# Recalibrated engine costs in the build-time pacing model, and the start condition of the state scans

A Trainium2 kernel in Tile, reviewed for correctness before it was run.

## The reference

~~~python
import math
import jax, jax.numpy as jnp
from jax import lax
import numpy as np
D_MODEL = 1024
BATCH = 1
SEQ = 2048
DEPTH = 1
GRID_W = 64
CTX_LEN = 256
D_MIX = D_MODEL
F_WIDTH = D_MIX // 4
N_FGROUPS = 4
FGROUP_DIM = F_WIDTH // N_FGROUPS
SSD_WIDTH = D_MIX - F_WIDTH
SSD_HEAD_DIM = 64
SSD_HEADS = SSD_WIDTH // SSD_HEAD_DIM
SSD_GROUPS = 4
HEADS_PER_GROUP = SSD_HEADS // SSD_GROUPS
D_STATE = 128
BC_WIDTH = SSD_GROUPS * D_STATE
CONV_DIM = SSD_WIDTH + 2 * BC_WIDTH
D_CONV = 7
CHUNK = 128
XBC_OFF = F_WIDTH + SSD_WIDTH
IN_WIDTH = XBC_OFF + CONV_DIM + 2 * SSD_HEADS
D_FF = -(-8 * D_MODEL // (3 * 256)) * 256
N_MOD = 6
EPS = 1e-6
kernel_name = 'fourier_ssd_hybrid_prefix_block'
def rms_norm(x, g):
    xf = x.astype(jnp.float32)
    y = xf * lax.rsqrt(jnp.mean(xf * xf, axis=-1, keepdims=True) + EPS)
    return (y * g.astype(jnp.float32)).astype(x.dtype)
def modulate(h, shift, scale):
    return h * (1 + scale) + shift
def conv_rows(u, w, bias, rows, row_len):
    b, L, ch = u.shape
    half = D_CONV // 2
    up = jnp.pad(u.reshape(b, rows, row_len, ch), ((0, 0), (0, 0), (half, half), (0, 0)))
    out = bias
    for k in range(D_CONV):
        out = out + up[:, :, k:k + row_len, :] * w[:, k]
    return out.reshape(b, L, ch)
def fourier_mix(u):
    b, L, _ = u.shape
    ug = u.reshape(b, L, N_FGROUPS, FGROUP_DIM).astype(jnp.float32)
    yf = jnp.fft.fft2(ug, axes=(1, 3), norm='ortho').real
    return yf.reshape(b, L, F_WIDTH).astype(u.dtype)
def ssd_scan(xdt, dA, Bm, Cm, h0, with_output):
    b, L = xdt.shape[:2]
    nc = L // CHUNK
    xq = xdt.reshape(b, nc, CHUNK, SSD_GROUPS, HEADS_PER_GROUP, SSD_HEAD_DIM)
    aq = dA.reshape(b, nc, CHUNK, SSD_GROUPS, HEADS_PER_GROUP)
    Bq = Bm.reshape(b, nc, CHUNK, SSD_GROUPS, D_STATE)
    Cq = Cm.reshape(b, nc, CHUNK, SSD_GROUPS, D_STATE)
    a_cs = jnp.cumsum(aq, axis=2)
    a_end = a_cs[:, :, -1]
    st = jnp.einsum('bcsgn,bcsgr,bcsgrp->bcgrpn', Bq, jnp.exp(a_end[:, :, None] - a_cs), xq)
    def step(h, inp):
        s_c, a_c = inp
        return jnp.exp(a_c)[..., None, None] * h + s_c, h
    h_fin, h_in = lax.scan(step, h0, (jnp.moveaxis(st, 1, 0), jnp.moveaxis(a_end, 1, 0)))
    if not with_output:
        return None, h_fin
    h_in = jnp.moveaxis(h_in, 0, 1)
    seg = a_cs[:, :, :, None] - a_cs[:, :, None]
    lower = jnp.tril(jnp.ones((CHUNK, CHUNK), dtype=bool))[:, :, None, None]
    decay = jnp.exp(jnp.where(lower, seg, -jnp.inf))
    scores = jnp.einsum('bcqgn,bcsgn->bcqsg', Cq, Bq)
    y_diag = jnp.einsum('bcqsg,bcqsgr,bcsgrp->bcqgrp', scores, decay, xq)
    y_off = jnp.einsum('bcqgn,bcgrpn,bcqgr->bcqgrp', Cq, h_in, jnp.exp(a_cs))
    return (y_diag + y_off).reshape(b, L, SSD_HEADS, SSD_HEAD_DIM), h_fin
def ssd_direction(xs, Bm, Cm, dt_raw, dt_bias, a_log, h0, with_output):
    b, L, _ = xs.shape
    dt = jax.nn.softplus(dt_raw.astype(jnp.float32) + dt_bias.astype(jnp.float32))
    dA = dt * -jnp.exp(a_log.astype(jnp.float32))
    xdt = xs.reshape(b, L, SSD_HEADS, SSD_HEAD_DIM) * dt[..., None]
    return ssd_scan(xdt, dA, Bm.reshape(b, L, SSD_GROUPS, D_STATE),
                    Cm.reshape(b, L, SSD_GROUPS, D_STATE), h0, with_output)
def ssd_bidir(xs, Bm, Cm, dt_raw, dt_bias, a_log, h0_fwd, h0_bwd, with_output):
    flip = lambda t: jnp.flip(t, axis=1)
    y_f, h_f = ssd_direction(xs, Bm, Cm, dt_raw[..., :SSD_HEADS], dt_bias[0], a_log[0], h0_fwd, with_output)
    y_b, h_b = ssd_direction(flip(xs), flip(Bm), flip(Cm), flip(dt_raw[..., SSD_HEADS:]),
                             dt_bias[1], a_log[1], h0_bwd, with_output)
    y = y_f + flip(y_b) if with_output else None
    return y, h_f, h_b
def mixer_inputs(h, w_in, conv_w, conv_b, rows, row_len, full):
    p = h @ (w_in if full else w_in[:, XBC_OFF:])
    if full:
        u_f, z, rest = p[..., :F_WIDTH], p[..., F_WIDTH:XBC_OFF], p[..., XBC_OFF:]
    else:
        u_f, z, rest = None, None, p
    xbc = jax.nn.silu(conv_rows(rest[..., :CONV_DIM], conv_w, conv_b, rows, row_len))
    dt_raw = rest[..., CONV_DIM:]
    xs = xbc[..., :SSD_WIDTH]
    Bm = xbc[..., SSD_WIDTH:SSD_WIDTH + BC_WIDTH]
    Cm = xbc[..., SSD_WIDTH + BC_WIDTH:]
    return u_f, z, xs, Bm, Cm, dt_raw
def mixer_output(u_f, z, xs, y, d_skip, g_ssd, w_out):
    b, L, _ = xs.shape
    y = y + xs.reshape(b, L, SSD_HEADS, SSD_HEAD_DIM) * d_skip[:, None]
    y = y.reshape(b, L, SSD_WIDTH).astype(xs.dtype)
    y = rms_norm(y * jax.nn.silu(z), g_ssd)
    return jnp.concatenate([fourier_mix(u_f), y], axis=-1) @ w_out
def swiglu(h, w_gate, w_up, w_down):
    return (jax.nn.silu(h @ w_gate) * (h @ w_up)) @ w_down
def setup_inputs(seed: int = 0) -> dict:
    key = jax.random.key(seed)
    ks = jax.random.split(key, 24)
    nrm = lambda k, shape, fan_in: jax.random.normal(k, shape, jnp.float32) * fan_in ** -0.5
    gain = lambda k, n: 1.0 + 0.05 * jax.random.normal(k, (DEPTH, n), jnp.float32)
    dt0 = jnp.exp(jax.random.uniform(ks[10], (DEPTH, 2, SSD_HEADS), jnp.float32)
                  * (math.log(0.1) - math.log(0.001)) + math.log(0.001))
    return {
        'x': jax.random.normal(ks[0], (BATCH, SEQ, D_MODEL), jnp.float32),
        'c': jax.random.normal(ks[1], (BATCH, D_MODEL), jnp.float32),
        'ctx': jax.random.normal(ks[2], (BATCH, CTX_LEN, D_MODEL), jnp.float32),
        'c_ctx': jax.random.normal(ks[3], (D_MODEL,), jnp.float32),
        'w_ada': nrm(ks[4], (DEPTH, D_MODEL, N_MOD * D_MODEL), D_MODEL),
        'b_ada': 0.01 * jax.random.normal(ks[5], (DEPTH, N_MOD * D_MODEL), jnp.float32),
        'g_pre_mix': gain(ks[6], D_MODEL),
        'g_post_mix': gain(ks[7], D_MODEL),
        'g_pre_ffn': gain(ks[8], D_MODEL),
        'g_post_ffn': gain(ks[9], D_MODEL),
        'w_in': nrm(ks[11], (DEPTH, D_MODEL, IN_WIDTH), D_MODEL),
        'conv_w': nrm(ks[12], (DEPTH, CONV_DIM, D_CONV), D_CONV),
        'conv_b': 0.01 * jax.random.normal(ks[13], (DEPTH, CONV_DIM), jnp.float32),
        'dt_bias': dt0 + jnp.log(-jnp.expm1(-dt0)),
        'a_log': jnp.log(jax.random.uniform(ks[14], (DEPTH, 2, SSD_HEADS), jnp.float32, 1.0, 16.0)),
        'd_skip': 1.0 + 0.1 * jax.random.normal(ks[15], (DEPTH, SSD_HEADS), jnp.float32),
        'g_ssd': gain(ks[16], SSD_WIDTH),
        'w_out': nrm(ks[17], (DEPTH, D_MIX, D_MODEL), D_MIX),
        'w_gate': nrm(ks[18], (DEPTH, D_MODEL, D_FF), D_MODEL),
        'w_up': nrm(ks[19], (DEPTH, D_MODEL, D_FF), D_MODEL),
        'w_down': nrm(ks[20], (DEPTH, D_FF, D_MODEL), D_FF),
    }
def reference(x, c, ctx, c_ctx, w_ada, b_ada, g_pre_mix, g_post_mix, g_pre_ffn, g_post_ffn,
              w_in, conv_w, conv_b, dt_bias, a_log, d_skip, g_ssd, w_out, w_gate, w_up, w_down):
    b = x.shape[0]
    rows = x.shape[1] // GRID_W
    ctx_len = ctx.shape[1]
    h0 = jnp.zeros((b, SSD_GROUPS, HEADS_PER_GROUP, SSD_HEAD_DIM, D_STATE), jnp.float32)
    for l in range(DEPTH):
        keep_ctx = l + 1 < DEPTH
        mx = (jax.nn.silu(c) @ w_ada[l] + b_ada[l])[:, None, :]
        sm_x, cm_x, gm_x, sf_x, cf_x, gf_x = jnp.split(mx, N_MOD, axis=-1)
        mc = jax.nn.silu(c_ctx) @ w_ada[l] + b_ada[l]
        sm_c, cm_c, gm_c, sf_c, cf_c, gf_c = jnp.split(mc, N_MOD, axis=-1)
        hc = modulate(rms_norm(ctx, g_pre_mix[l]), sm_c, cm_c)
        uf_c, z_c, xs_c, B_c, C_c, dt_c = mixer_inputs(hc, w_in[l], conv_w[l], conv_b[l], 1, ctx_len, keep_ctx)
        y_c, hf_c, hb_c = ssd_bidir(xs_c, B_c, C_c, dt_c, dt_bias[l], a_log[l], h0, h0, keep_ctx)
        hx = modulate(rms_norm(x, g_pre_mix[l]), sm_x, cm_x)
        uf_x, z_x, xs_x, B_x, C_x, dt_x = mixer_inputs(hx, w_in[l], conv_w[l], conv_b[l], rows, GRID_W, True)
        y_x, _, _ = ssd_bidir(xs_x, B_x, C_x, dt_x, dt_bias[l], a_log[l], hf_c, hb_c, True)
        x = x + gm_x * rms_norm(mixer_output(uf_x, z_x, xs_x, y_x, d_skip[l], g_ssd[l], w_out[l]), g_post_mix[l])
        hx2 = modulate(rms_norm(x, g_pre_ffn[l]), sf_x, cf_x)
        x = x + gf_x * rms_norm(swiglu(hx2, w_gate[l], w_up[l], w_down[l]), g_post_ffn[l])
        if keep_ctx:
            out_c = mixer_output(uf_c, z_c, xs_c, y_c, d_skip[l], g_ssd[l], w_out[l])
            ctx = ctx + gm_c * rms_norm(out_c, g_post_mix[l])
            hc2 = modulate(rms_norm(ctx, g_pre_ffn[l]), sf_c, cf_c)
            ctx = ctx + gf_c * rms_norm(swiglu(hc2, w_gate[l], w_up[l], w_down[l]), g_post_ffn[l])
    return x
_drawn_inputs = setup_inputs
def setup_inputs(seed=0):
    import zlib
    import numpy as np
    out = dict(_drawn_inputs(seed))
    spreads = {}
    factors = {'ctx': 5.439, 'c_ctx': 3.494, 'b_ada': 3.351, 'conv_b': 8.0, 'd_skip': 27.769}
    for name, (base, spread) in spreads.items():
        noise = np.random.default_rng([zlib.crc32(name.encode()), seed]).standard_normal(out[name].shape)
        drawn = base * np.exp(spread * noise) if base else spread * noise
        out[name] = __import__('jax').numpy.asarray(drawn.astype(out[name].dtype))
    for name, factor in factors.items():
        out[name] = (out[name] * factor).astype(out[name].dtype)
    return out
~~~

## The kernel before

This version passed the check below.

Parts that the change does not touch are left out, as marked.

~~~python
import heapq
import math
from contextlib import ExitStack
from types import SimpleNamespace
import numpy as np
import concourse.bass as bass
import concourse.tile as tile
from concourse import mybir
from concourse._compat import with_exitstack
F32 = mybir.dt.float32
F32R = mybir.dt.float32r
BF16 = mybir.dt.bfloat16
I32 = mybir.dt.int32
AF = mybir.ActivationFunctionType
ALU = mybir.AluOpType
PSUM = bass.MemoryType.PSUM
DRAM = bass.MemoryType.DRAM
P = 128
D = 1024
KD = D // P
SEQ = 2048
CTX = 256
NCH = SEQ // P
HALF = 1024
ROW = 64
UF0, Z0, X0, B0, C0, DT0 = 0, 256, 1024, 1792, 2304, 2816
XB, BB, CB, ZB = 6, 4, 4, 6
NH = 12
HD = 64
NG = 4
HPG = 3
GW = HPG * HD
DFF = 2816
NF = DFF // P
EPS = 1e-6
# ... lines 36 to 61 left out
class Pace:
    def __init__(self):
        self.now, self.t, self.busy, self.heap, self.count = 0.0, 0.0, {}, [], 0
        self.window, self.hurry, self.issued, self.forced = False, False, 0, 0
    def charge(self, engine, cost):
        self.issued += 1
        if engine == "PE":
            self.now += cost
            self.t = max(self.t, self.now)
        else:
            start = max(self.busy.get(engine, 0.0), self.t)
            self.busy[engine] = start + cost
            self.t = start + cost + 0.15
    def start(self, gen, delay=0.0):
        chain = SimpleNamespace(gen=gen, done=False, t=self.now + delay)
        self.push(chain)
        return chain
    def push(self, chain):
        self.count += 1
        heapq.heappush(self.heap, (chain.t, self.count, chain))
    def step(self, chain):
        self.t = chain.t
        wait = next(chain.gen, self)
        chain.done = wait is self
        chain.t = self.t + (0.0 if chain.done else wait or 0.0)
        self.t = self.now
    def due(self):
        while self.heap and self.heap[0][0] <= self.now:
            chain = heapq.heappop(self.heap)[2]
            if not chain.done:
                self.step(chain)
                if not chain.done:
                    self.push(chain)
    def drain(self, *chains, until=lambda: False):
        self.forced += 1
        for chain in chains:
            while not chain.done and not until():
                issued = self.issued
                self.step(chain)
                if self.issued == issued and not chain.done and self.heap:
                    other = heapq.heappop(self.heap)[2]
                    if not other.done:
                        if other is not chain:
                            self.step(other)
                        if not other.done:
                            self.push(other)
        self.forced -= 1
class Paced:
    def __init__(self, engine, name, pace):
        self.engine, self.name, self.pace, self.table = engine, name, pace, None
    def __getattr__(self, op):
        issue = getattr(self.engine, op)
        def call(out, *args, **kw):
            r = issue(out, *args, **kw)
            n = math.prod(out.shape[1:])
            if self.name == "PE":
                fp32 = op == "matmul" and args[1].dtype == F32
                n = args[1].shape[-1] if op == "matmul" else 2 * P
                cost = max(n, 64) * (4 if fp32 else 1) / 2400
            elif self.name == "ACT":
                cost = 0.19 + n * 0.00075
                table = args[1] if op == "activation" and args[1] in (AF.Silu, AF.Exp, AF.Sigmoid, AF.Ln) else None
                if table not in (None, self.table):
                    self.table, cost = table, cost + 1.3
            elif self.name == "DVE":
                cost = 0.06 + n / (1920 if op in ("tensor_scalar", "tensor_copy") else 960)
            else:
                cost = 0.15 + n * 0.0021
            self.pace.charge(self.name, cost)
            return r
        return call
@with_exitstack
def fourier_ssd_block(ctx, tc, a):
    nc = tc.nc
    pace = Pace()
    V, S, G, T = (Paced(e, n, pace) for e, n in
                  ((nc.vector, "DVE"), (nc.scalar, "ACT"), (nc.gpsimd, "POOL"), (nc.tensor, "PE")))
    dma = nc.sync.dma_start
    put = nc.scalar.dma_start
    x_d = a["x"].rearrange("b t d -> (b t) d")
    ctx_d = a["ctx"].rearrange("b t d -> (b t) d")
    w_in = a["w_in"].rearrange("l (k p) c -> p (l k) c", p=P)
    w_ada = a["w_ada"].rearrange("l d c -> (l d) c")
    w_out = a["w_out"].rearrange("l d c -> (l d) c")
    w_gate = a["w_gate"].rearrange("l (k p) c -> p (l k) c", p=P)
    w_up = a["w_up"].rearrange("l (k p) c -> p (l k) c", p=P)
    w_down = a["w_down"].rearrange("l (f k p) c -> p (l k) f c", k=2, p=P)
    out_d = a["out"].rearrange("b t d -> (b t) d")
    cp = ctx.enter_context(tc.tile_pool(name="cp", bufs=1))
    sm = ctx.enter_context(tc.tile_pool(name="sm", bufs=1))
    dp = ctx.enter_context(tc.tile_pool(name="dp", bufs=1, space=DRAM))
    pms = ExitStack()
    pm = pms.enter_context(tc.tile_pool(name="pm", bufs=2, space=PSUM))
    ap = ctx.enter_context(tc.tile_pool(name="ap", bufs=2))
    wp = ctx.enter_context(tc.tile_pool(name="wp", bufs=2))
    gs = ExitStack()
    cq = gs.enter_context(tc.tile_pool(name="cq", bufs=1))
    g_ = gs.enter_context(tc.tile_pool(name="g", bufs=2))
    pxs = ExitStack()
    px = pxs.enter_context(tc.tile_pool(name="px", bufs=2, space=PSUM))
    def mm():
        return pm.tile([P, 2, 512], F32, tag="mm", name="mm")
    def pair():
        return px.tile([P, 2, 512], F32, tag="y", name="y", bufs=1)
    def bank():
        return px.tile([P, 512], F32, tag="a", name="a")
    def act(slot, dt=F32R, shape=(P, KD, 512)):
        return ap.tile(list(shape), dt, tag=slot, name="act" + slot)
    def scratch(name, shape):
        return dp.tile(shape, F32, tag=name, name=name)
    def wload(src, shape):
        raw = wp.tile(shape, F32, tag="raw", name="raw", bufs=4)
        dma(raw, src)
        return raw
    def wparts(raw, shape, engine=V, first=None, pool=wp, tags=("hi", "lo")):
        hi = pool.tile(shape, F32R, tag=tags[0], name="hi")
        (first.tensor_copy if first else S.copy)(hi, raw)
        lo = pool.tile(shape, F32R, tag=tags[1], name="lo")
# ... lines 180 to 183 left out
    def rsqrt_steps(ssq, n, scale, out):
        ms = sm.tile([P, n], F32, tag="rq_ms", name="rq_ms", bufs=4)
        V.tensor_scalar(ms, ssq, scale, EPS, ALU.mult, ALU.add)
        yield
        y = sm.tile([P, n], F32, tag="rq_y", name="rq_y", bufs=7)
# ... lines 189 to 201 left out
    ident = cp.tile([P, P], F32, name="ident")
    put(ident, a["k_c"][:, 0:P])
    kc = cq.tile([P, 3 * P + 24], F32, name="kc")
# ... lines 205 to 207 left out
    ones = cp.tile([P, P], F32, name="ones")
    V.memset(ones, 1.0)
    mhalf = cp.tile([P, 4], F32, name="mhalf")
    V.memset(mhalf, -0.5)
    def load_rows(pool, src, tags=("xt",) * 4):
        xt = []
        for t, rows in enumerate(src):
            xx = pool.tile([P, D], F32, tag=tags[t], name="xt", bufs=4 if tags[t] == "xt" else 2)
# ... lines 216 to 218 left out
    def norm_steps(pool, xt, junk="v"):
        n = len(xt)
        ssq = pool.tile([P, 4], F32, tag="ssq", name="ssq")
        for t in range(n):
            jk = pool.tile([P, D], BF16, tag=junk, name="junk")
# ... lines 224 to 231 left out
    def modulate_steps(pool, xt, hi, lo, scol, shcol, psum, tags=("v",), share=False, ks=range(KD)):
        n = len(xt)
        w = n * P
        for k in ks:
# ... lines 236 to 238 left out
            v = pool.tile([P, 512], F32, tag=tags[k % len(tags)], name="v")
# ... lines 240 to 249 left out
    crow = g_.tile([16, P], F32, tag="v", name="crow")
# ... lines 251 to 256 left out
    ccol = cp.tile([P, 16], F32, name="ccol")
    V.tensor_copy(ccol, pt[:, 0:16])
    ccol2 = ccol.rearrange("p (j k) -> p k j", j=2)
    vrow = g_.tile([44, P], F32, tag="v", name="vrow")
# ... lines 261 to 264 left out
    aneg = cp.tile([P, 24], F32, name="aneg")
    put(aneg, a["a_log"].rearrange("l d h -> (l d h)").partition_broadcast(P))
    vcol = cp.tile([P, 44], F32, name="vcol")
    gpre, gssd, convb, bcol = vcol[:, 0:8], vcol[:, 8:14], vcol[:, 14:28], vcol[:, 28:44]
    c32 = g_.tile([P, KD, 32], F32, tag="lh", name="c32", bufs=1)
# ... lines 270 to 275 left out
    mcs = cp.tile([P, 2, 16], F32, name="mcs")
# ... lines 277 to 298 left out
    def ada_steps():
        for i in range(4):
            acc = g_.tile([P, D], F32, tag="adacc", name="adacc", bufs=1)
            for kb in range(KD):
                wa = wp.tile([P, D], F32, tag="raw", name="adaw", bufs=4)
# ... lines 304 to 314 left out
            br = wp.tile([1, D], F32, tag="raw", name="br", bufs=4)
# ... lines 316 to 322 left out
            if i != 1:
                gr = wp.tile([1, D], F32, tag="raw", name="gr", bufs=4)
# ... lines 325 to 331 left out
    lda = cq.tile([P, NCH, 24], F32, name="lda")
    eacs = cq.tile([P, NCH, 24], F32, name="eacs")
    dtb1 = cq.tile([P, NCH, NH], F32, name="dtb1")
    scs = cq.tile([P, NCH + 2, 24], F32, name="scs")
    hdec = cq.tile([P, NCH + 2, 24], F32, name="hdec")
    z0 = cq.tile([P, 4, 5, 2, 4], F32, name="z0")
# ... lines 338 to 352 left out
    def vacate(tag):
        b = held[tag].pop(0)
        pace.drain(chains[b], until=lambda: b in read)
    def place(bi):
        tag = "y" if places[0] % places[1] == 2 else "m"
# ... lines 358 to 376 left out
    def dt_section(acts, sec, ps, done):
# ... lines 378 to 388 left out
        sb = g_.tile([48, HALF], F32, tag="tok", name="dt_sb")
        S.copy(sb[:, 0 : nch * P], ps[0:48].rearrange("p a b -> p (a b)")[:, 0 : nch * P])
        done()
        dtp = g_.tile([P, 6, 192], F32, tag="dtp", name="dtp", bufs=1)
        v, u, z, q, dt, da = (dtp[:, i, 0:n24] for i in range(6))
        yield
        def b24(t):
# ... lines 396 to 402 left out
        yield
        V.scalar_tensor_tensor(u, v, -1.0, v, ALU.mult, ALU.max)
        yield
        S.activation(u, u, AF.Sigmoid, scale=-1.0)
# ... lines 407 to 421 left out
        yield
        V.tensor_scalar(v, v, 0.0, None, ALU.max)
        yield
        V.scalar_tensor_tensor(dt, q, 2.0, v, ALU.mult, ALU.add)
        yield
        V.tensor_tensor(v3(da), v3(dt), b24(aneg), op=ALU.mult)
        yield
        ps = bank()
# ... lines 430 to 440 left out
        yield
        V.tensor_tensor(scs[:, c0 : c0 + nch, :].rearrange("p c h -> p (c h)"), z, dt, op=ALU.mult)
        if sec < 2:
            V.tensor_copy(dtb1[:, c0 : c0 + nch, :], v3(dt)[:, :, NH:])
            V.tensor_scalar(u, dt, 1.2e-38, None, ALU.max)
            yield
            S.activation(u, u, AF.Ln)
# ... lines 448 to 450 left out
            at = g_.tile([96, 2, P], F32, tag="v", name="dt_at")
# ... lines 452 to 456 left out
    def conv(ps, n, row, j, res, done):
        long = n == HALF
        acc = g_.tile([P, n], F32, tag="acc" if long else "sc", name="acc")
# ... lines 460 to 464 left out
        for k in (2, 4, 1, 5, 0, 6):
            off = k - 3
            w = row - abs(off)
            o, i = max(0, -off), max(0, off)
            while convs[0] is not acc:
                yield 0.1
# ... lines 471 to 473 left out
        convs.pop(0)
        done()
        S.activation(acc, acc, AF.Silu)
        res.append(acc)
        yield 1.5
    def to_tokens(acc, n, dst, j):
        nt = n // P
        st = g_.tile([P, HALF], F32, tag="tok", name="tok")[:, 0:n]
# ... lines 482 to 489 left out
    def column_block(kind, j, sec, ps, done):
        n = CTX if sec == 2 else HALF
        row = CTX if sec == 2 else ROW
        res = []
        if kind == "x":
            yield from conv(ps, n, row, j, res, done)
            yield from to_tokens(res[0], n, xtok_d[sec], j)
        elif kind == "B":
            yield from conv(ps, n, row, XB + j, res, done)
            if sec < 2:
                put(bT_d[sec][j], res[0])
            yield from to_tokens(res[0], n, btok_d[sec], j)
        elif kind == "C":
            yield from conv(ps, n, row, XB + BB + j, res, done)
            put(cT_d[sec][j], res[0])
        elif kind == "z":
            sz = g_.tile([P, HALF], F32, tag="tok", name="sz")
            S.activation(sz, ps, AF.Silu)
            done()
            put(szT_d[sec][j], sz)
            last_sz[:] = [sz]
        elif kind == "u":
            uf = g_.tile([P, HALF], F32, tag="tok", name="uf")
            S.copy(uf, ps)
            done()
            put(ufT_d[sec][j], uf)
    off = {"u": UF0, "z": Z0, "x": X0, "B": B0, "C": C0}
# ... lines 517 to 520 left out
    def weighted(ci, d, xt):
        xd = g_.tile([P, NH * HD], F32, tag="xd", name="xd", bufs=1)
        G.tensor_tensor(heads(xd), heads(xt), hb(scs[:, ci, d * NH : (d + 1) * NH]), op=ALU.mult)
        return xd
    def chunk_state(ci, d, xd, bt, h_prev, h, ahead=None):
# ... lines 526 to 541 left out
        xd = ahead and weighted(*ahead)
        yield max(0.0, t - pace.t)
        return xd
    def new_h():
        return g_.tile([P, NH * HD], F32, tag="h", name="h")
    hstate = {"f": None, "b": None}
    hbfin_d = scratch("hbfin", [P, NH * HD])
    def load_tok(c):
        sec, i = (2, c - NCH) if c >= NCH else divmod(c, 8)
        xt = g_.tile([P, NH * HD], F32, tag="l_x", name="l_x")
        dma(xt, xtok_d[sec][i])
        bt = g_.tile([P, BB * P], F32, tag="l_b", name="l_b")
        dma(bt, btok_d[sec][i])
        return xt, bt
    def scan_steps(sec):
        if sec == 2:
# ... lines 558 to 564 left out
            h = g_.tile([P, NH * HD], F32, tag="dtp", name="hc", bufs=1)
# ... lines 566 to 584 left out
    def spare():
        yield
        while not (pace.hurry or pace.forced) and pace.busy["DVE"] > pace.now + 1.2:
            yield 0.1
    def butterfly(dst, src, pool, form=lambda t: t):
        s = pool[:, 0:2, :]
        d = pool[:, 2:4, :]
# ... lines 592 to 594 left out
        s0, s1, d0, d1 = (form(t) for t in (s[:, 0, :], s[:, 1, :], d[:, 0, :], d[:, 1, :]))
        half = (lambda t, i: t[:, i]) if len(s0.shape) > 2 else (lambda t, i: t[:, i * P : (i + 1) * P])
        V.tensor_tensor(dst(0), s0, s1, op=ALU.add)
        V.tensor_tensor(dst(2), s0, s1, op=ALU.subtract)
# ... lines 599 to 603 left out
    def fourier_steps():
# ... lines 605 to 611 left out
        for j in range(4):
            va, sd = (g_.tile([P, 4, 256], F32, tag="xt", name="va", bufs=4) for _ in range(2))
# ... lines 614 to 621 left out
            yield
            yield from butterfly(lambda p: tt[:, p, j, :], va, sd)
            for ps_ in ((1, 2), (3,)) if j else ():
                turned = []
# ... lines 626 to 636 left out
        fo = [[g_.tile([P, HALF], F32, tag="xt", name="fo", bufs=4) for _ in range(2)] for _ in range(2)]
        st = {}
        for group_ in ((0,), (2,), (1, 3)):
            kfs = {}
            for p in group_:
                kf = {1: tt[:, 2], 3: tt[:, 1]}.get(p)
                if kf is None:
                    kf = g_.tile([P, 4, 2, P], F32, tag="dtp", name="kf", bufs=1)
                else:
                    kf = kf.rearrange("p q (i l) -> p q i l", i=2)
                st[p] = wk[:, 8 * (p > 1) : 8 * (p > 1) + 8].rearrange("p (q c) (g f) -> p q c g f", c=2, f=HD)
                yield from butterfly(lambda q: st[p][:, q, :, :, 0:32], tt[:, p], tt[:, 0] if p else wk[:, 8:12],
                                     lambda t: t.rearrange("p (c g f) -> p c g f", c=2, f=32))
                dma(kf, a["k_f"][:, p])
                kfs[p] = kf
# ... lines 652 to 681 left out
    c_, light = group("B", 2) + group("x", 2), group("z", 0)[4:] + group("u", 0)
    blocks = group("z", 0)[:4] + [("dt", 0, 2)]
    for i, blk in enumerate(light + group("B", 0)):
        blocks += c_[i : i + 1] + [blk]
    blocks += c_[8:]
    x_ = group("x", 0)
    blocks += x_[:5] + [("dt", 0, 0)] + x_[5:] + group("C", 0)
    u_, b_, x_, z_ = group("u", 1), group("B", 1), group("x", 1), group("z", 1)
    cl = group("C", 1)
    blocks += u_ + [("dt", 0, 1)] + b_ + x_
    blocks += [cl[0], z_[0], cl[1], z_[1], cl[2], cl[3]] + z_[2:]
    def modulated(sec, xt, slot, *how):
        s = 1 if sec == 2 else 0
# ... lines 695 to 697 left out
    def want(bi):
        if bi < len(blocks) and blocks[bi][0] != "dt":
            kind, j, sec = blocks[bi]
            c0 = off[kind] + j * P
            wraw[bi] = wload(w_in[:, :, c0 : c0 + P], [P, KD, P])
# ... lines 703 to 706 left out
    PAIRS = ((3, 2), (1, 0))
    NJ = NF // 2
    GATE_UP = (w_gate, w_up)
    TOGETHER = ((0, 0), (0, NJ - 1), (1, 0))
# ... lines 711 to 731 left out
    def weight_block(j, m, i):
# ... lines 733 to 737 left out
        if i == 1:
            s1, s2 = (ta[0].tile([P, 4, P], F32, tag="ws", name="ws", bufs=4) for _ in range(2))
# ... lines 740 to 744 left out
        if i == 2:
            s = ta[0].tile([P, 4, P], F32, tag="ws", name="ws", bufs=4)
# ... lines 747 to 752 left out
    def make(kind, p, j, m, i):
# ... lines 754 to 757 left out
        w = wp.tile([P, 2, 4, P], F32R, tag=("hi", "lo")[pos[1] % 2], name="wa")
# ... lines 759 to 763 left out
    ORDER = ((1, 2, 6, 7, 4, 5, 3), (1, 6, 7, 4, 5, 3, 2))
    PIECE = {1: 0, 2: 1, 4: 2, 5: 3, 6: 4, 7: 5, 3: 6}
    SHARE = (("A", (11, 0), (11, 1)), ("A", (21, 0), (21, 1)), ("q", (11, 2), (22, 2)), ("B", (21, 2), (12, 2)),
# ... lines 767 to 770 left out
    def qslot(shape, dt=F32):
        return ff.p3.tile(list(shape), dt, tag="q", name="slot")
# ... lines 773 to 783 left out
    def hidden_loads(ahead):
        while hpos[0] < min(hpos[1] + ahead + 1, 14 * ((NJ + 1) // 2)):
# ... lines 786 to 788 left out
            raw = wp.tile([P, 2, 512], F32, tag="raw", name="hraw", bufs=4)
# ... lines 790 to 792 left out
    def down_parts(p, i, f):
# ... lines 794 to 797 left out
        def temp():
            return ta[0].tile([P, 512], F32, tag="ws", name="wt", bufs=4)
# ... lines 800 to 815 left out
        w = wp.tile([P, 2, 512], F32R, tag=("hi", "lo")[pos[1] % 2], name="wd")
# ... lines 817 to 820 left out
        h = ta[0].tile([P, 2, 512], F32R, tag=tag, name="hd", bufs=bufs)
# ... lines 822 to 833 left out
    mcol = cp.tile([P, 16], F32, name="mcol")
    wo_hi, wo_lo, hs = [], [], {}
    ordered = {mybir.EngineType.PE, mybir.EngineType.DVE, mybir.EngineType.Activation, mybir.EngineType.Pool}
    def chunk_loads(c, fourier=True):
# ... lines 838 to 841 left out
        ch.hf = g_.tile([P, NH * HD], F32, tag="lh", name="l_h", bufs=1)
        dma(ch.hf, hin_d[c])
        ch.bT = g_.tile([P, BB, P], F32, tag="v", name="l_bT")
        dma(ch.bT, bT_d[s].rearrange("g n q -> n g q")[:, :, cs])
        ch.cT = g_.tile([P, CB, P], F32, tag="l_cT", name="l_cT")
        dma(ch.cT, cT_d[s].rearrange("g n q -> n g q")[:, :, cs])
        off = g_.tile([P, D], F32, tag="u", name="off")
# ... lines 849 to 856 left out
    def gate_load(ch):
        s, i = divmod(ch.c, 8)
        src = szT_d[s].rearrange("j f q -> f j q")[:, :, i * P : (i + 1) * P]
        ch.sz = g_.tile([P, ZB, P], F32, tag="tok", name="l_sz")
# ... lines 861 to 865 left out
    def decay_loads(ch):
# ... lines 867 to 869 left out
        for g in range(NG):
            ab = g_.tile([P, 2, HPG, P], F32, tag="xt", name="ab", bufs=4)
# ... lines 872 to 874 left out
    def fourier_split(ch):
        ch.yh = wp.tile([P, KD, P], F32R, tag="hi", name="yh")
        ch.yl = wp.tile([P, KD, P], F32R, tag="lo", name="yl")
# ... lines 878 to 885 left out
    def scores(ch):
# ... lines 887 to 890 left out
        ch.sc = g_.tile([P, NG, P], F32, tag="sc", name="sc")
        S.copy(ch.sc.rearrange("p g q -> p (g q)"), ps)
        dg = g_.tile([P, NG, P], F32, tag="v", name="dg")
        ch.ds = g_.tile([P, NG], F32, tag="ds", name="ds")
# ... lines 895 to 897 left out
    def state_terms(ch):
        ch.offb = g_.tile([P, NH * HD], F32, tag="adacc", name="offb", bufs=1)
# ... lines 900 to 928 left out
    def skip_terms(ch):
        dq = g_.tile([P, NH], F32, tag="dq", name="dq")
# ... lines 931 to 934 left out
        xq = g_.tile([P, NH * HD], F32, tag="xd", name="xq", bufs=1)
# ... lines 936 to 974 left out
    def gate(ch):
        ch.yg = g_.tile([P, ZB, P], F32, tag="acc", name="yg")
# ... lines 977 to 988 left out
    def out_mm(ps, ch, ks, n, of=None):
        of = of or ks
        for k in ks:
            for j, (a_, w_) in enumerate(((ch.yh, wo_hi[n]), (ch.yl, wo_hi[n]), (ch.yh, wo_lo[n]))):
# ... lines 993 to 998 left out
    def fourier_out(ch):
        if ch.c > 0:
            ch.o = wp.tile([P, D], F32, tag="raw", name="o", bufs=4)
# ... lines 1002 to 1007 left out
    def mix_out(ch, pool=g_, tag="v"):
        V.scalar_tensor_tensor(ch.o, ch.py.rearrange("p a b -> p (a b)"), ch.r1[0], ch.o, ALU.mult, ALU.add)
        jk = pool.tile([P, D], BF16, tag=tag, name="jk", bufs=2 if pool is g_ else 4)
        sq = sm.tile([P, 1], F32, tag="sq1", name="sq1", bufs=2)
# ... lines 1012 to 1016 left out
    def residual_load(ch):
        if ch.c > 0:
            ch.xr = wp.tile([P, D], F32, tag="raw", name="xr", bufs=4) if ch.c > 2 else g_.tile([P, D], F32, tag="acc", name="xr")
# ... lines 1020 to 1023 left out
    def tile_norm(t, pair, xf, pool, tag, bufs):
        r, q = divmod(t, 4)
        xn = pool.tile([P, D], F32, tag=tag, name="xn", bufs=bufs)
        dma(xn, x2_d[4 * pair[r] + 3 - q])
        sq = sm.tile([P, 1], F32, tag="sq2", name="sq2", bufs=2)
# ... lines 1029 to 1055 left out
    EARLY = 4
    TILE_AT = (13, 12, 10, 9, 7, 6, 4, 3)
# ... lines 1058 to 1067 left out
    def chunk_step(c, ch, nx, pv):
# ... lines 1069 to 1107 left out
        if c + 2 in TILE_AT:
            t = TILE_AT.index(c + 2)
            steps(prep.pop(t))
            md = tile_modulate(t, normed.pop(t), xf, lambda: mm().rearrange("p a b -> p (a b)"), KD)
            next(md)
        out_mm(ch.py, ch, range(2, 2 + EARLY), 1, range(2, KD))
# ... lines 1114 to 1147 left out
    def wo_load(n, kp):
        raw = wp.tile([P, 2, 512], F32, tag="raw", name="wo", bufs=4)
# ... lines 1150 to 1172 left out
    def post_mix_rows():
        hs["gmix"] = g_.tile([P, D], F32, tag="dtp", name="gmix", bufs=1)
        dma(hs["gmix"], mods_d[0].rearrange("a d -> (a d)").partition_broadcast(P))
        mr = g_.tile([16, P], F32, tag="v", name="mr")
# ... lines 1177 to 1193 left out
    with tc.manual_schedule(engines=ordered):
        mrow = g_.tile([P, 256], F32, tag="l_b", name="mrow")
# ... lines 1196 to 1204 left out
        wide = [g_.tile([P, 2, 512], F32, tag=tag, name="xT", bufs=1) for tag in ("dtp", "adacc")]
        xT = [w[:, i, :] for w in wide for i in range(2)]
        xT += [g_.tile([P, 512], F32, tag=tag, name="xT", bufs=bufs) for tag, bufs in (("xd", 1), ("h", 2), ("h", 2), ("l_x", 2))]
# ... lines 1208 to 1223 left out
        dtraw = g_.tile([P, KD, 24], F32, tag="l_x", name="dtraw")
        dma(dtraw, w_in[:, :, DT0 : DT0 + 24])
        dma(kc, a["k_c"][:, P:])
        convw = cq.tile([P, 14, 7], F32, name="convw")
        dma(convw, a["conv_w"].rearrange("l (j p) k -> p (l j) k", p=P))
        dtb = cq.tile([P, 24], F32, name="dtb")
        dma(dtb, a["dt_bias"].rearrange("l d h -> (l d h)").partition_broadcast(P))
        dsk = cq.tile([P, NH], F32, name="dsk")
        want(6)
        dma(dsk, a["d_skip"].rearrange("l h -> (l h)").partition_broadcast(P))
        def modulate0(k):
            v = g_.tile([P, 512], F32, tag=("v", "l_cT")[k % 2], name="v")
# ... lines 1236 to 1240 left out
        for bi in first:
            for k in range(4):
# ... lines 1243 to 1252 left out
                if q == 7:
                    mrow = g_.tile([P, 256], F32, tag="l_b", name="mrow")
# ... lines 1255 to 1262 left out
        w48 = g_.tile([P, KD, 48], F32R, tag="lh", name="w48", bufs=1)
# ... lines 1264 to 1271 left out
        def gates(bi, i):
            sz = g_.tile([P, 512], F32, tag="l_b", name="sz")
# ... lines 1274 to 1286 left out
            for k in range(KD):
                if bi == 0:
                    steps(nm2, 3)
                if bi == 1:
                    steps(m02, 1)
                    if k == 1:
                        S.copy(w48[:, :, 0:24], dtraw)
                        V.tensor_tensor(w48[:, :, 24:48], dtraw, w48[:, :, 0:24].bitcast(F32), op=ALU.subtract)
                project_step(pz[bi % 2], wq[bi], acts[0][1], bi // 2, k)
            gates(bi, 1)
            if bi == 2:
                steps(split(5))
        pace.t = pace.now
        for e in pace.busy:
            pace.busy[e] = pace.now
        ada = pace.start(ada_steps(), 10.0)
        chains, splits, scan, prep1, begun = {}, {}, {}, {}, {}
        nblk = len(blocks)
        plain = [bi for bi in range(nblk) if blocks[bi][0] != "dt"]
        nth = {bi: i for i, bi in enumerate(plain)}
        def after(bi, n):
            i = nth[bi] + n
            return plain[i] if i < len(plain) else nblk
        def section_chain(i, slot_free):
            xt = load_rows(g_, section_rows(1, i))
            yield 7.0
            yield from norm_steps(g_, xt, "sc")
            yield from when(slot_free, ())
            hi, lo = act("CA"[i]), act("CA"[i])
            acts[1].append((hi, lo, 512))
            chain = [pace.start(modulate_steps(g_, xt, hi, lo, scc[:, 0, :], shc[:, 0, :], bank, ("v",), True, range(o, KD, 2)))
                     for o in range(2)]
            yield from when(lambda: all(c.done for c in chain), ())
        def when(ready, gen):
            while not ready():
                yield 0.5
            yield from gen
        def settled(kinds, sec):
            return all(b in chains and chains[b].done for b in range(2, nblk) if blocks[b][0] in kinds and blocks[b][2] == sec)
        def finish_block(bi, ps):
            kind, j, sec = blocks[bi]
            live = [chains[b] for b in plain if b in chains and not chains[b].done and (blocks[b][2] == 2) == (sec == 2)]
            pace.drain(*live[:-1])
            two = after(bi, 2)
            brief = two < nblk and any(blocks[b][2] == 2 for b in (after(bi, 1), two))
            splits[two] = pace.start(split(two, *((V, V) if brief and blocks[two][2] != 2 else (V,) if brief else (G,))))
            chains[bi] = pace.start(column_block(kind, j, sec, ps.rearrange("p a b -> p (a b)"), lambda: read.add(bi)))
        def late_steps():
            fourier_load(pend[0])
            decay_loads(pend[0])
            yield from when(lambda: hasattr(pend[0], "sc"), weights(pend[0]))
        late = []
        acts[1] = []
        splits[5], splits[6] = pace.start(iter(())), pace.start(split(6))
        first1 = min(b for b in plain if blocks[b][2] == 1)
        bi = 4
        while bi < nblk:
            kind, j, sec = blocks[bi]
            if kind == "dt":
                pace.drain(*[chains[b] for b in chains if blocks[b][0] == "dt"])
                if sec == 0:
                    pace.drain(scan[2])
                chains[bi] = pace.start(dt_section(acts[sec], sec, place(bi), lambda bi=bi: read.add(bi)))
                pace.due()
                bi += 1
                continue
            want(after(bi, 2))
            pace.drain(splits[bi])
            pace.now = max(pace.now, splits[bi].t)
            if (kind, j, sec) == ("x", 1, 0):
                prep1[0] = pace.start(section_chain(0, lambda: True))
            if (kind, j, sec) == ("C", 0, 0):
                pace.drain(prep1[0])
                prep1[1] = pace.start(section_chain(1, lambda: 1 in begun))
            if bi == first1:
                b1 = after(bi, 1)
                want(after(bi, 3))
                pz = [place(bi), place(b1)]
                pace.drain(splits[b1])
                for i, b in ((0, bi), (0, b1), (1, bi), (1, b1)):
                    if i == 1 and b == bi:
                        pace.drain(prep1[1])
                    for k in range(KD):
                        project_step(pz[b - bi], wq[b], acts[1][i], i, k)
                        pace.due()
                    if i == 1:
                        finish_block(b, pz[b - bi])
                fnet = pace.start(when(lambda: settled("u", 1), fourier_steps()))
                late.append(pace.start(when(lambda: fnet.done, load_wo(0, "B"))))
                bi += 2
                continue
            if bi == plain[-3]:
                pace.window = None
                pace.drain(ada)
                pace.drain(*[chains[b] for b in chains if blocks[b][0] != "z"], scan[1])
                places[1] = 1
                vacate("y")
                begin_outputs()
                pend.append(chunk_loads(NCH - 1, False))
                front = pace.start(chunk_front(pend[0]), 5.0)
                wts = pace.start(when(lambda: fnet.done, late_steps()), 1.0)
            if bi == plain[-2]:
                pace.hurry = True
                pace.drain(*late)
                wo_raw.extend(wo_load(1, kp) for kp in range(KD // 2))
            if bi == plain[-1]:
                pace.due()
                pace.drain(fnet, front, wts)
                wo1 = load_wo(1, "C")
            if after(bi, 1) == first1:
                ps = project(bi, wq.pop(bi), acts[sec], lambda: begun.update({1: True}))
            elif bi == plain[-1]:
                ps = project(bi, wq.pop(bi), acts[sec], beside=wo1)
            else:
                ps = project(bi, wq.pop(bi), acts[sec])
            finish_block(bi, ps)
            if kind == "x" and j == XB - 1:
                scan[sec] = pace.start(when(lambda sec=sec: settled("xB", sec), scan_steps(sec)), 8.0)
            bi += 1
        fourier_split(pend[0])
        pace.window = None
        pace.drain(chains[plain[-1]], chains[plain[-2]])
        wo_rest.append(wo1)
        post_mix_rows()
        xf = [act("A", F32) for _ in range(2)]
        ch, pv = pend[0], None
        gate_load(ch)
        nx = chunk_loads(NCH - 2)
        ff = SimpleNamespace()
        def feed_forward(ch, r1):
            gs.close()
            ff.p3 = ctx.enter_context(tc.tile_pool(name="p3", bufs=3, reuse_waits="tile"))
            ta.append(ctx.enter_context(tc.tile_pool(name="ta", bufs=2, reuse_waits="tile")))
            ff.x = xs0 = Blocks(xf)
            xs0.parts(0)
            fetch(1)
            steps(r1)
            xs0.parts(4)
            rows = ff.p3.tile([P, 4, D], F32, tag="q", name="rows")
            hs["gmix"], ch.xr, ch.o = (rows[:, i] for i in range(3))
            dma(hs["gmix"], mods_d[0].rearrange("a d -> (a d)").partition_broadcast(P))
            residual_load(ch)
            fourier_out(ch)
            quad_load()
            fetch(2)
        hgate_d = [[scratch(f"hg{p}{j}", [P, 2, 7, 512]) for j in range((NJ + 1) // 2)] for p in range(2)]
        def slot(i):
            tag = "qBBCqqC"[i]
            if tag == "q":
                return ff.p3.tile([P, 2, 4, 512], F32R, tag="q", name="slot")
            return act(tag, F32R, (P, 2, 4, 512))
        def mbank(tag):
            return ff.pac.tile([P, 512], F32, tag=tag, name="m" + tag, bufs=1)
        class Blocks:
            def __init__(self, xf):
                self.xf, self.slots = xf, {}
            def parts(self, i):
# ... lines 1444 to 1455 left out
        def gate_up(p, blocks, step, last):
            late = idle
            for j in range(NJ):
# ... lines 1459 to 1465 left out
                for m, i in sequence(p, j):
# ... lines 1467 to 1469 left out
                    ps = b1[m] if i in (0, 4) else s.b[{5: 2, 6: 3}.get(i, i)]
                    w, x = next_w(), blocks.slots[i]
                    for k in range(4):
                        for n, (wi, xi) in enumerate(((0, 0), (0, 1), (1, 0))):
                            T.matmul(ps, w[:, wi, k, :], x[:, xi, k, :], start=i < 4 and k == 0 and n == 0,
                                     stop=k == 3 and n == 2, skip_group_check=i > 3)
                    if i in (3, 4) and m == 0 and sg is None:
                        sg = [ta[0].tile([P, 2, 512], F32, tag="sg", name="sg", bufs=3) for _ in range(2)]
                    if i == 0:
                        s.u2 = ta[0].tile([P, 512], F32, tag="u", name="u2", bufs=4)
                        S.copy(s.u2, ps)
                    elif i in (1, 2):
                        if i == 1:
                            V.tensor_tensor(s.u2, s.u2, ps, op=ALU.add)
                        if 1 in s.b and 2 in s.b:
                            s.u3 = ta[0].tile([P, 512], F32, tag="u", name="u3", bufs=4)
                            V.tensor_tensor(s.u3, s.u2, s.b[2], op=ALU.add)
                    else:
# ... lines 1488 to 1494 left out
                        else:
# ... lines 1496 to 1499 left out
                            else:
                                if together:
                                    c = s.u3 if i == 6 else u
                                else:
                                    c = u if i != 5 else ta[0].tile([P, 512], F32, tag="u", name="c", bufs=4)
                                V.tensor_tensor(c, u, ps, op=ALU.add)
                                (V if together or i == 6 else G).tensor_tensor(out, out, c, op=ALU.mult)
                    if j == NJ - 1 and m == 1:
                        last(i)
# ... lines 1509 to 1515 left out
        def hidden(p, j, sg, last):
            (a11, a21), (a12, a22) = ((sg[r][:, 0], sg[r][:, 1]) for r in range(2))
            s = ta[0].tile([P, 4, 512], F32, tag="hs", name="hs", bufs=1)
# ... lines 1519 to 1538 left out
        ff.pac = pas.enter_context(tc.tile_pool(name="pac", bufs=1, space=PSUM, reuse_waits="tile"))
        xs0 = ff.x
        def prepare():
            for t in range(8):
                for _ in tile_norm(t, PAIRS[1], xf1, ta[0], "xt", 2):
                    yield
                yield
                for _ in tile_modulate(t, normed.pop(t), xf1, lambda: mbank("t"), 4):
                    pass
                yield
# ... lines 1549 to 1588 left out
    pb = ctx.enter_context(tc.tile_pool(name="pb", bufs=8, space=PSUM, reuse_waits="tile"))
    gffn = [ta[0].tile([P, 512], F32, tag="u", name="gffn", bufs=4) for _ in range(2)]
# ... lines 1591 to 1593 left out
    def squares(src, sq, t, n):
        jk = ta[0].tile([P, 512], BF16, tag="u", name="jk", bufs=4)
# ... lines 1596 to 1601 left out
    def finish(p, r, o, sq):
        ss = ta[0].tile([P, 4], F32, tag="fss", name="fss", bufs=2)
# ... lines 1604 to 1615 left out
    def finish_last(p, o, sq, acc):
        b = PAIRS[p][0]
        for t in range(4):
            sq1 = ta[0].tile([P, 1], F32, tag="fsq1", name="fsq1", bufs=4)
            jk = ta[0].tile([P, 512], BF16, tag="u", name="jk", bufs=4)
            S.activation(jk, acc[t], AF.Square, accum_out=sq1)
            ss = ta[0].tile([P, 1], F32, tag="fss1", name="fss1", bufs=4)
# ... lines 1623 to 1626 left out
            y = wp.tile([P, D], F32, tag="raw", name="y", bufs=4)
# ... lines 1628 to 1630 left out
            for n in (1, 0):
                yh, oh, x2 = y[:, half[n]], (o[:, t, half[1]] if n else y[:, half[0]]), ff.x2[:, t, half[n]]
                if t < 2 or (t == 2 and n):
                    S.activation(yh, oh, AF.Copy, scale=rq[0])
                    G.tensor_tensor(yh, yh, x2, op=ALU.add)
# ... lines 1636 to 1652 left out
    def down(p, prev):
# ... lines 1654 to 1656 left out
        for pos_, i in enumerate(order):
            begin, keep = i in (1, 6, 7, 5), i in (2, 4, 3)
            if begin:
                banks = [pb.tile([P, 512], F32, tag="b", name="b") for _ in range(4)]
# ... lines 1661 to 1683 left out
            if i == 1:
                ff.o1 = qslot((P, 4, D))
                sq1, sq2 = (ta[0].tile([P, 4, 2], F32, tag="fsq", name="fsq", bufs=3) for _ in range(2))
# ... lines 1687 to 1721 left out
_INS = ["x", "c", "ctx", "c_ctx", "w_ada", "b_ada", "g_pre_mix", "g_post_mix", "g_pre_ffn", "g_post_ffn", "w_in",
        "conv_w", "conv_b", "dt_bias", "a_log", "d_skip", "g_ssd", "w_out", "w_gate", "w_up", "w_down"]
def kernel(**inputs):
# ... lines 1725 to 1729 left out
    for name in _INS + list(consts):
        arr = np.ascontiguousarray(consts[name] if name in consts else inputs[name])
        arrays[f"in_{name}_dram"] = arr
        args[name] = nc.dram_tensor(f"in_{name}_dram", arr.shape, mybir.dt.from_np(arr.dtype), kind="ExternalInput").ap()
    args["out"] = nc.dram_tensor("out_0_dram", (1, SEQ, D), F32, kind="ExternalOutput").ap()
# ... lines 1735 to 1739 left out
~~~

## The change

The kernel interleaves its generator chains while it is being built, using a small cost model of PE, ACT, DVE and POOL. The change brings that model closer to measured behaviour: each PE instruction carries a small fixed cost, DVE instructions carry a larger one, and wide `scalar_tensor_tensor` operations such as the convolution taps carry a larger one still. Because the interleaving then shifts, the start of a section's state scan no longer leans on elapsed time. It now waits for the section's x and B blocks, its dt chain and the context scan.

~~~diff
--- before.py
+++ after.py
@@ -116,16 +116,17 @@
             n = math.prod(out.shape[1:])
             if self.name == "PE":
                 fp32 = op == "matmul" and args[1].dtype == F32
                 n = args[1].shape[-1] if op == "matmul" else 2 * P
-                cost = max(n, 64) * (4 if fp32 else 1) / 2400
+                cost = max(n, 64) * (4 if fp32 else 1) / 2400 + 0.0135
             elif self.name == "ACT":
                 cost = 0.19 + n * 0.00075
                 table = args[1] if op == "activation" and args[1] in (AF.Silu, AF.Exp, AF.Sigmoid, AF.Ln) else None
                 if table not in (None, self.table):
                     self.table, cost = table, cost + 1.3
             elif self.name == "DVE":
-                cost = 0.06 + n / (1920 if op in ("tensor_scalar", "tensor_copy") else 960)
+                taps = op == "scalar_tensor_tensor" and n >= CTX
+                cost = (0.2 if taps else 0.08) + n / (1920 if op in ("tensor_scalar", "tensor_copy") else 960)
             else:
                 cost = 0.15 + n * 0.0021
             self.pace.charge(self.name, cost)
             return r
@@ -1322,8 +1323,11 @@
                 yield 0.5
             yield from gen
         def settled(kinds, sec):
             return all(b in chains and chains[b].done for b in range(2, nblk) if blocks[b][0] in kinds and blocks[b][2] == sec)
+        def ready_to_scan(sec):
+            dt_done = any(chains[b].done for b in chains if blocks[b] == ("dt", 0, sec))
+            return settled("xB", sec) and dt_done and (sec == 2 or scan[2].done)
         def finish_block(bi, ps):
             kind, j, sec = blocks[bi]
             live = [chains[b] for b in plain if b in chains and not chains[b].done and (blocks[b][2] == 2) == (sec == 2)]
             pace.drain(*live[:-1])
@@ -1400,9 +1404,9 @@
             else:
                 ps = project(bi, wq.pop(bi), acts[sec])
             finish_block(bi, ps)
             if kind == "x" and j == XB - 1:
-                scan[sec] = pace.start(when(lambda sec=sec: settled("xB", sec), scan_steps(sec)), 8.0)
+                scan[sec] = pace.start(when(lambda sec=sec: ready_to_scan(sec), scan_steps(sec)), 8.0)
             bi += 1
         fourier_split(pend[0])
         pace.window = None
         pace.drain(chains[plain[-1]], chains[plain[-2]])
~~~

## The check

The check is the build for the chip, then a run in the instruction-level simulator with its race detector on. The run must end, and the outputs must be finite and agree with the reference within bounds. The ways it can end:

A. it passes
B. a data race: two accesses to the same memory (SBUF, PSUM or DRAM) that nothing orders, a PSUM bank conflict among them
C. a semaphore race: a wait that different increments can meet, or an increment or clear that is not ordered with a wait and can change what the wait sees
D. deadlock or hang: instructions wait on each other for ever, whether the build finds the cycle, the simulator stops, or the run times out
E. NaN or inf turns up in an output or on the way
F. wrong values: finite, but they differ from the reference by more than the check allows
G. a read of memory that was never written or still holds another tile's data, or an access out of bounds
H. the build refuses the kernel: no space, an operand or instruction that the hardware rules do not allow, or a check of the builder such as low-precision accumulation
I. the chip stops the program with an error

## The review, before the run

No operand, shape, dtype or tile size changes. `Paced.call` issues the instruction first and then charges a cost, so the edit moves only the order in which chains are emitted. Under `tc.manual_schedule(engines=ordered)` that order is the program order on PE, DVE, ACT and Pool. The faults to look for are a read emitted before its write, or a slot asked for before its holder's last use is emitted.

**Scan start.** `scan_steps` uses `scs`, which `dt_section` writes near its end. The old condition `settled("xB", sec)` said nothing about dt. `ready_to_scan` now requires that chain to be done. It also protects the single `dtp` slot, which `dt_section` and the context state `hc` share.

**Build-time hang.**
- `scan[2]` is created at the last context x block, and `("dt", 0, 0)` comes later in `blocks`. That branch drains every dt chain before `pace.drain(scan[2])`, so the dt clause is met. The remaining context x and B chains advance because `drain` steps another chain from the heap when nothing is issued.
- `scan[0]` starts after that drain, so `scan[2].done` is already true.
- `scan[1]` is drained in the same call as all non-z chains, which stand ahead of it in the argument list.
- The test is only evaluated after `scan[2]` exists, so there is no KeyError, and there is no cycle among the three scans.

**Forward state from section 0 to section 1.** The guard does not name `scan[0]`. Four C blocks and all of section 1's u, B and x blocks lie between the two starts. At 48 matmuls × 0.227 ≈ 10.9 µs a block, that is well over 150 modelled µs for eight chunks. Safe by distance.

**PSUM.** `vacate` drains the holding chain `until=lambda: b in read`, whatever the costs. The visible `bank()` users give no sign of a change in how long a bank is held.

**`acc` and `tok`, two slots each.** `finish_block` drains `live[:-1]` within each class, so at most two long convolutions hold `acc`. `convs[0] is not acc` serialises the taps. A context convolution now models as 7 × 0.467 = 3.3 µs instead of 2.3, which spreads the `to_tokens` phases and eases `tok`.

**`raw`, four slots.** `want` runs two blocks ahead (three at `first1`), and splits are drained before projection. The ada chain adds a tile or two whose uses follow closely.

**`dtp` in the Fourier part.** `kf` comes after four butterfly rounds, while dt(1) is a short chain with no `spare()` visible in it. A dearer DVE delays the Fourier chain at least as much.

**`v`.** Section chain 0 starts at x block 1 of section 0, and dt(0) starts four blocks (about 43 µs) later. Its modulation should be over before `dt_at` needs a slot. `prep1[1]` is drained before dt(1).

**Least trusted place:** `norm_steps(g_, xt, "sc")` in `section_chain`. Its junk tile shares two `sc` slots with the last two context convolutions, and no explicit wait orders them.
- The junk write falls about 2.9 + 2.9 + 10.9 + 7.0 ≈ 24 µs after the last B block of section 0 is projected.
- Ahead of release stand one long convolution, then a context convolution, its Silu, the 1.5 µs pause and its transposes. With no backlog that is about 16 to 19 µs.
- DVE work per mixed pair of blocks is now dearer, so some lag may build up.
- Three things limit the lag: `pace.now = max(pace.now, splits[bi].t)`, the forced drain in `finish_block`, and the slower PE model, which moves the junk write later too.
- One released slot is enough, since each junk tile dies at once. The margin is thin but positive.

**Numerics and races.** The arithmetic is the same, and Tile still derives its waits from tile accesses. DRAM scratch reads in the scans remain behind `settled`. Uninitialised reads are less likely than before because of the dt clause.

Chances: A 0.70, B 0.03, C 0.01, D 0.15, E 0.01, F 0.03, G 0.04, H 0.02, I 0.01.

Forecast: A

## The result

The version passed the check.

## An earlier try

An earlier version of this change read memory that it had not written, or went out of bounds:

~~~text
RuntimeError: Attempt to read data for sbuf tensor scs_127 (id: 28) accessed memory that's uninitialized
~~~

From that version to this one:

~~~diff
--- before.py
+++ after.py
@@ -56,31 +56,28 @@
     p = np.arange(4)[None, :, None, None]
     q = np.arange(4)[None, None, :, None]
     l1 = np.arange(P)[None, None, None, :]
     a2 = 2 * np.pi * ((n1 * (16 * l1 + p + 4 * q)) % SEQ) / SEQ
     k_f = np.stack([np.cos(a2), np.sin(a2)], axis=3).astype(np.float32)
     return {"k_c": np.ascontiguousarray(k_c), "k_f": np.ascontiguousarray(k_f)}
 class Pace:
     def __init__(self):
         self.now, self.t, self.busy, self.heap, self.count = 0.0, 0.0, {}, [], 0
-        self.port = 0.0
         self.window, self.hurry, self.issued, self.forced = False, False, 0, 0
-    def charge(self, engine, cost, port=False):
+    def charge(self, engine, cost):
         self.issued += 1
         if engine == "PE":
             self.now += cost
             self.t = max(self.t, self.now)
         else:
-            start = max(self.busy.get(engine, 0.0), self.t, self.port if port else 0.0)
+            start = max(self.busy.get(engine, 0.0), self.t)
             self.busy[engine] = start + cost
             self.t = start + cost + 0.15
-            if port:
-                self.port = start + cost
     def start(self, gen, delay=0.0):
         chain = SimpleNamespace(gen=gen, done=False, t=self.now + delay)
         self.push(chain)
         return chain
     def push(self, chain):
         self.count += 1
         heapq.heappush(self.heap, (chain.t, self.count, chain))
     def step(self, chain):
         self.t = chain.t
@@ -111,36 +108,33 @@
         self.forced -= 1
 class Paced:
     def __init__(self, engine, name, pace):
         self.engine, self.name, self.pace, self.table = engine, name, pace, None
     def __getattr__(self, op):
         issue = getattr(self.engine, op)
         def call(out, *args, **kw):
             r = issue(out, *args, **kw)
             n = math.prod(out.shape[1:])
-            port = self.name == "POOL"
             if self.name == "PE":
                 fp32 = op == "matmul" and args[1].dtype == F32
                 n = args[1].shape[-1] if op == "matmul" else 2 * P
                 cost = max(n, 64) * (4 if fp32 else 1) / 2400 + 0.0135
             elif self.name == "ACT":
                 cost = 0.19 + n * 0.00075
                 table = args[1] if op == "activation" and args[1] in (AF.Silu, AF.Exp, AF.Sigmoid, AF.Ln) else None
                 if table not in (None, self.table):
                     self.table, cost = table, cost + 1.3
             elif self.name == "DVE":
-                quick = op in ("tensor_scalar", "tensor_copy")
                 taps = op == "scalar_tensor_tensor" and n >= CTX
-                cost = (0.22 if taps else 0.08) + n / (1920 if quick else 960)
-                port = op in ("tensor_tensor", "scalar_tensor_tensor") and not taps and n >= P
+                cost = (0.2 if taps else 0.08) + n / (1920 if op in ("tensor_scalar", "tensor_copy") else 960)
             else:
                 cost = 0.15 + n * 0.0021
-            self.pace.charge(self.name, cost, port)
+            self.pace.charge(self.name, cost)
             return r
         return call
 @with_exitstack
 def fourier_ssd_block(ctx, tc, a):
     nc = tc.nc
     pace = Pace()
     V, S, G, T = (Paced(e, n, pace) for e, n in
                   ((nc.vector, "DVE"), (nc.scalar, "ACT"), (nc.gpsimd, "POOL"), (nc.tensor, "PE")))
     dma = nc.sync.dma_start
@@ -1324,18 +1318,21 @@
             chain = [pace.start(modulate_steps(g_, xt, hi, lo, scc[:, 0, :], shc[:, 0, :], bank, ("v",), True, range(o, KD, 2)))
                      for o in range(2)]
             yield from when(lambda: all(c.done for c in chain), ())
         def when(ready, gen):
             while not ready():
                 yield 0.5
             yield from gen
         def settled(kinds, sec):
             return all(b in chains and chains[b].done for b in range(2, nblk) if blocks[b][0] in kinds and blocks[b][2] == sec)
+        def ready_to_scan(sec):
+            dt_done = any(chains[b].done for b in chains if blocks[b] == ("dt", 0, sec))
+            return settled("xB", sec) and dt_done and (sec == 2 or scan[2].done)
         def finish_block(bi, ps):
             kind, j, sec = blocks[bi]
             live = [chains[b] for b in plain if b in chains and not chains[b].done and (blocks[b][2] == 2) == (sec == 2)]
             pace.drain(*live[:-1])
             two = after(bi, 2)
             brief = two < nblk and any(blocks[b][2] == 2 for b in (after(bi, 1), two))
             splits[two] = pace.start(split(two, *((V, V) if brief and blocks[two][2] != 2 else (V,) if brief else (G,))))
             chains[bi] = pace.start(column_block(kind, j, sec, ps.rearrange("p a b -> p (a b)"), lambda: read.add(bi)))
         def late_steps():
@@ -1402,19 +1399,19 @@
                 wo1 = load_wo(1, "C")
             if after(bi, 1) == first1:
                 ps = project(bi, wq.pop(bi), acts[sec], lambda: begun.update({1: True}))
             elif bi == plain[-1]:
                 ps = project(bi, wq.pop(bi), acts[sec], beside=wo1)
             else:
                 ps = project(bi, wq.pop(bi), acts[sec])
             finish_block(bi, ps)
             if kind == "x" and j == XB - 1:
-                scan[sec] = pace.start(when(lambda sec=sec: settled("xB", sec), scan_steps(sec)), 8.0)
+                scan[sec] = pace.start(when(lambda sec=sec: ready_to_scan(sec), scan_steps(sec)), 8.0)
             bi += 1
         fourier_split(pend[0])
         pace.window = None
         pace.drain(chains[plain[-1]], chains[plain[-2]])
         wo_rest.append(wo1)
         post_mix_rows()
         xf = [act("A", F32) for _ in range(2)]
         ch, pv = pend[0], None
         gate_load(ch)
~~~

## Which parts matter

Each of these was run through the same check:

- the change without its part at lines 120 to 120 (from `cost = max(n, 64) * (4 if fp32 else 1) / 2400`) of the kernel before: passed the check
- the change without its part at lines 127 to 127 (from `cost = 0.06 + n / (1920 if op in ("tensor_scalar", "tensor_copy") else`) of the kernel before: passed the check

## Why

`Paced.call` issues the instruction and only then charges a cost, so the new costs change no operand. They change which generator is stepped next. Under `tc.manual_schedule(engines=ordered)` that order becomes program order on PE, DVE, ACT and Pool. The danger is a read traced before its write: Tile then has no earlier write to make it wait for.

**`scs`, the place that failed.**
- The writer is in `dt_section`, on DVE: `V.tensor_tensor(scs[:, c0 : c0 + nch, :].rearrange("p c h -> p (c h)"), z, dt, op=ALU.mult)`.
- A reader is `weighted`, on Pool, through `hb(scs[:, ci, d * NH : (d + 1) * NH])`.
- In the kernel before, the scan began on `settled("xB", sec)` after a delay of 8.0. That test never looks at the dt chain, so in the printed code nothing but the modelled times put the write first.
- `ready_to_scan` adds `dt_done`. A chain is done only when its generator has ended, so the `scs` write is traced before any step of that section's scan.

The earlier try had the old condition and a different cost model (a `port` term, and 0.22 for the taps). It stopped with "Attempt to read data for sbuf tensor scs_127 (id: 28) accessed memory that's uninitialized". That fits the mechanism: new costs moved the scan ahead of the dt chain.

**No build-time hang from the new wait.**
- `("dt", 0, 2)` is started at `bi = 4`, before any context x block creates `scan[2]`.
- The `sec == 0` branch drains all dt chains and then `scan[2]`. Inside `drain`, a step that issues nothing lets another chain from the heap run.
- For section 0, `("dt", 0, 0)` stands between `x_[:5]` and `x_[5:]`, so its chain exists before the last x block creates `scan[0]`. By then `scan[2].done` is true.
- For section 1, dt follows `u_` and precedes `b_` and `x_`. `scan[1]` is drained at `plain[-3]`, after all non-z chains in the same call.

**A small slip that would have broken it (not run).** The condition is passed as `lambda sec=sec: ready_to_scan(sec)`. Without the default argument, the waiting `scan[2]` would see `sec == 0` at the dt branch. It would then wait for section 0 x blocks not yet projected, and for `scan[2].done`, which is itself. `pace.drain(scan[2])` would never return.

**The costs.** A 512-column one-pass matmul goes from 0.2133 to 0.2268. A 1024-wide tap goes from 1.127 to 1.267. In a long block the six taps in the visible loop cover 16 rows of `w` columns, 976 to 1008 in all, so each adds 0.14 and together they add 0.84. In a context block `w` is 253 to 255, below `CTX`, so a tap that writes only its `w` columns takes the 0.08 base (the lines that issue it are left out). The DVE operations printed in `dt_section` are at most 192 wide, below `CTX`, so they take the 0.08 base too. Without the PE part the version passed, and without the DVE part it passed. Neither cost edit alone is needed for correctness, and the order holds under all three settings run with the guard.

**Not settled.**
- The step from the earlier try changes two things, the costs and the guard. The guard alone on the earlier costs, and the present costs without the guard, are not run. The error text names the tensor but not the section or chunk.
- Nothing in `ready_to_scan` makes section 1 wait for `scan[0]`. What orders the two is distance in the block list, or lines left out.
- The `sc` slots shared by `norm_steps(g_, xt, "sc")` and the context convolutions passed under these costs; how much room is left is not shown.

## On a chip

The pass says nothing about whether the new costs match a chip. The Trainium skill's SBUF page says that a VectorE instruction with two SBUF inputs contends with a GpSimd instruction that reads SBUF; this version's cost model has no term for this (the earlier try's `port` was one), and no chip run is shown.

## The review in hindsight

The forecast was right. The deciding step was "The old condition `settled("xB", sec)` said nothing about dt. `ready_to_scan` now requires that chain to be done", followed by checking that each new wait can be met: dt drained before `scan[2]`, `scan[2]` done before `scan[0]` exists, and non-z chains ahead of `scan[1]`. The earlier try's error names `scs`, the tensor whose hand-over that step examined.

One real weakness is the step on the forward state: "Safe by distance." That is the same kind of ordering, by modelled time and not by a condition, that the earlier try lost on `scs`. The review's figure of well over 150 modelled µs makes it plausible, but a stated drain or condition would have closed it, and none is visible.

The review's "7 × 0.467" for a context convolution takes every tap as 256 wide, but `w = row - abs(off)` makes six of them 253 to 255, below `CTX`; if they write only those columns, the figure is too high. The `sc` estimate under "Least trusted place" gives a thin margin from approximate times. The passing runs neither confirm the numbers nor show how close the slots came to blocking.

## What to carry to other kernels

When a build-time cost model decides the order in which generators emit instructions, a change of costs can move a read ahead of its write. For each chain, list the tensors it reads and check that its start condition, or a drain before it starts, names the chain that writes each one; a delay is not such a condition. After adding a wait, check that the awaited chain already exists and can advance at every forced drain, and that the waiter cannot end up waiting for itself.
